# A change to a kernel

A Trainium2 kernel in raw Bass. Each change is traced through the code before it is run; then its result is given, and at the end why.

## The inputs

From the reference program:

~~~python
D_MODEL = 2048
BATCH = 1
SEQ = 256
DEPTH = 1
DEC_BATCH = 8
DEC_SEQ = 8
PAST_LEN = 2048
PAGE_SIZE = 128
N_HEADS = 16
HEAD_DIM = 64
N_KV = 4
GROUP = N_HEADS // N_KV
CMP_LEN = 32
CMP_STRIDE = 16
SEL_BLOCK = 64
SEL_TOP = 16
WINDOW = 512
Q_CHUNK = 64
WIN_QBLK = 128
SSM_WIDTH = D_MODEL // 2
SSM_GROUP = 16
SSM_NGROUPS = SSM_WIDTH // SSM_GROUP
SSM_STATE = 64
D_FF = ((-(-8 * D_MODEL // 3)) + 255) // 256 * 256
Q_COLS = N_HEADS * HEAD_DIM
KV_COLS = N_KV * HEAD_DIM
IN_COLS = Q_COLS + 6 * KV_COLS + 3 * N_HEADS + SSM_WIDTH + 2 * D_MODEL
EPS = 1e-6
NEG = -1e30
FORCE_SCORE = 1e4
kernel_name = 'nsa_s5_gated_hybrid_step'
~~~

The reference program's inputs, by name, type and shape:

~~~text
x_prompt: float32 [1, 256, 2048]
x_sample: float32 [8, 8, 2048]
cache_kv: float32 [1, 160, 128, 4, 4, 64]
state_win: float32 [1, 8, 512, 2, 4, 64]
state_ssm_re: float32 [1, 8, 64, 64]
state_ssm_im: float32 [1, 8, 64, 64]
page_table: int32 [8, 16]
g_mix: float32 [1, 2048]
w_in: float32 [1, 2048, 7728]
w_cmp_pe: float32 [1, 2, 32, 64]
w_cmp_pool: float32 [1, 2, 32]
w_cmp_phi: float32 [1, 2, 64, 64]
w_attn_out: float32 [1, 1024, 2048]
ssm_lam_re: float32 [1, 64, 64]
ssm_lam_im: float32 [1, 64, 64]
ssm_log_dt: float32 [1, 64]
ssm_b_re: float32 [1, 64, 64, 16]
ssm_b_im: float32 [1, 64, 64, 16]
ssm_c_re: float32 [1, 64, 16, 64]
ssm_c_im: float32 [1, 64, 16, 64]
ssm_d: float32 [1, 1024]
w_glu: float32 [1, 1024, 4096]
w_out: float32 [1, 2048, 2048]
g_ffn: float32 [1, 2048]
w_gate: float32 [1, 2048, 5632]
w_up: float32 [1, 2048, 5632]
w_down: float32 [1, 5632, 2048]
g_final: float32 [2048]
~~~

## The kernel

This version passes the check below. Parts that the changes do not touch are left out, as marked.

~~~python
from contextlib import ExitStack, contextmanager
import numpy as np
import concourse.bass as bass
from concourse import mybir
F32 = mybir.dt.float32
F32R = mybir.dt.float32r
I32 = mybir.dt.int32
ALU = mybir.AluOpType
ACT = mybir.ActivationFunctionType
AX_X = mybir.AxisListType.X
P = 128
DM = 2048
SEQ = 256
NB, NQ = 8, 8
NT = SEQ + NB * NQ
KT = DM // P
NH, HD, NKV, GRP = 16, 64, 4, 4
PAST, PAGE = 2048, 128
NPG = PAST // PAGE
WIN = 512
NG, NS, CH = 64, 64, 16
SSMW = NG * CH
DFF = 5632
FT = DFF // P
L = 8
NCH = NT // L
NPC = SEQ // L
GH = NG // 2
EPS = 1e-6
BIG = 1e30
FORCED = 1e4
NC_P = 15
NC_S = 127
NBLK = 33
SC = 0.125
C_Q, C_KV, C_GT, C_U, C_MG = 0, 1024, 2560, 2608, 3632
TWO_PI_HI = 6.28125
TWO_PI_LO = float(np.float32(2 * np.pi - 6.28125))
MAGIC = 12582912.0
def slope(h):
    return float(2.0 ** (-8.0 * (h + 1) / NH))
def small_constants():
    r = np.arange(P)
    parts = {}
    parts["ident"] = np.eye(P)
    parts["same"] = ((r[:, None] // 32 == r[None, :] // 32) & (r[:, None] % 8 == r[None, :] % 8))
    k = np.arange(SEQ)
    d = 128 + r[:, None] - k[None, :]
    parts["half"] = r[:, None] // 64 == np.arange(2)[None, :]
    parts["distp"] = np.where(d >= 0, d, BIG)
    end = np.arange(NC_P) * 16 + 31
    bias, valid = [], []
    for qt in range(2):
        q = qt * 128 + r
        dist = q[:, None] - end[None, :]
        ok = dist >= 0
        valid.append(ok)
        for h in range(NH):
            bias.append(np.where(ok, -np.float32(slope(h)) * dist, -BIG))
    parts["biascp"] = np.concatenate(bias, 1)
    parts["validcp"] = np.concatenate(valid, 1)
    c = np.arange(P) * 16
    s = np.arange(NBLK) * 64
    parts["overlap"] = (c[:, None] < s[None, :] + 64) & (c[:, None] + 31 >= s[None, :])
    m = np.zeros((P, 3, P))
    for br in range(3):
        for h in range(NH):
            m[br * NH + h, br, h * 8:h * 8 + 8] = 1
    parts["gatesel"] = m.reshape(P, -1)
    parts["qmask"] = r[:, None] % 8 == np.arange(8)[None, :]
    parts["submask"] = r[:, None] // 16 == np.arange(8)[None, :]
    parts["chandiag"] = r[:, None] % 16 == np.arange(16)[None, :]
    h, q = r // 8, r % 8
    sl = np.array([slope(x) for x in h], np.float32)[:, None]
    parts["biascs"] = -sl * (2048 + q[:, None] - (np.arange(NC_S) * 16 + 31)[None, :]).astype(np.float32)
    at, cols = {}, 0
    for name, a in parts.items():
        at[name] = (cols, cols + a.shape[1])
        cols += a.shape[1]
    return np.concatenate([np.asarray(a, np.float32) for a in parts.values()], 1), at
def key_biases():
    r = np.arange(P)
    q = r % 8
    sl = np.array([slope(x) for x in r // 8], np.float32)[:, None]
    d = 2048 + q[:, None] - np.arange(PAST + NQ)[None, :]
    sel = np.where(d >= 0, -sl * d.astype(np.float32), -BIG)
    d = 512 + q[:, None] - np.arange(WIN + NQ)[None, :]
    win = np.where((d >= 0) & (d < WIN), -sl * d.astype(np.float32), -BIG)
    pages = sel[:, :PAST].reshape(P, 4, 4, PAGE).transpose(0, 2, 1, 3).reshape(P, PAST)
    return np.concatenate([pages, sel[:, PAST:], win], 1).astype(np.float32)
_, CAT = small_constants()
CW = max(b for _, b in CAT.values())
def build(nc, ins, outs):
    (x_prompt, x_sample, cache_kv, state_win, h0_re, h0_im, page_table, g_mix, w_in, w_pe, w_pool, w_phi,
     w_ao, lam_re, lam_im, log_dt, b_re, b_im, c_re, c_im, ssm_d, w_glu, w_out, g_ffn, w_gate, w_up,
     w_down, g_final, consts, kbias) = ins
    (y_prompt, y_sample, kvr_prompt, win_prompt, sre_prompt, sim_prompt, kvr_sample, win_sample,
     sre_sample, sim_sample) = outs
# ... lines 99 to 105 stand in the diff
                sems[name] = nc.alloc_semaphore(name if name.startswith(lasting) else f"{name}_{blocks[0]}")
# ... lines 107 to 117 stand in the diff
        cst = sb("cst", [P, CW])
        ones = sb("ones", [P, P])
        xT = sb("xT", [P, KT, NT])
        oT = sb("oT", [P, 8, NT])
        ysT = sb("ysT", [P, 8, NT])
        gcol = sb("gcol", [P, 48])
        gN = sb("gN", [P, 2, 48])
        gS = sb("gS", [P, 3, NB])
        poolw = sb("poolw", [P, 2, 2, 8])
        pec = sb("pec", [P, 2])
        phi = sb("phi", [P, 2, P])
        pw = sb("pw", [P, 2, 64])
        ks = sb("ks", [P, 4, NB * NQ])
        rstd = sb("rstd", [P, NT])
        rcol = sb("rcol", [P, 3])
        ssum = sb("ssum", [P, 3, 2])
        sq = sb("sq", [P, 2, NT])
        ptab = sb("ptab", [P, NB * NPG], I32)
        kept = ctx.enter_context(ExitStack())
        raw, w_hi, w_lo = [], [], []
        place = {}
        def open_weights(stack, name):
            for s in range(2):
                for slots, kind, dt in ((raw, "raw", F32), (w_hi, "hi", F32R), (w_lo, "lo", F32R)):
                    slots[s:s + 1] = [stack.enter_context(nc.sbuf_tensor(f"{name}_{kind}{s}", [P, KT * P], dt))]
        def open_arena(stack, name):
            left = nc.sbuf_bytes_remaining
            size = (left() if callable(left) else left) // 4 - 16
            place["size"] = size
            place["arena"] = stack.enter_context(nc.sbuf_tensor(name, [P, size], F32))
        def C(name, rows=P):
            a, b = CAT[name]
            return cst[0:rows, a:b]
        def scratch(region=None, size=None):
            if region is None:
                region, size = place["arena"][:, :], place["size"]
            at = [0]
            def take(width):
                a = at[0]
                at[0] += width
                assert at[0] <= size, at[0]
                return region[:, a:a + width]
            return take
        ident = C("ident")
        x_dram = nc.dram_tensor("x_scratch", [P, KT, NT], F32).ap()
        sg_dram = nc.dram_tensor("gate_scratch", [P, 32, NT], F32).ap()
        y_dram = nc.dram_tensor("y_scratch", [NT, SSMW], F32).ap()
        steps_before = [0]
        dmas_before = [0]
        class Job:
            def __init__(self, n, kt, columns, dmas=1, joined=False, wide=1):
                self.n, self.kt, self.columns, self.dmas, self.joined = n, kt, columns, dmas, joined
                self.wide, self.width = wide, wide * P
                self.base, self.landed = steps_before[0], dmas_before[0]
                steps_before[0] += n
                dmas_before[0] += n * dmas * 16
        def load_tile(eng, job, i, s, slot_queue=None):
            eng.wait_ge(S(f"split_ready{s}"), i + (job.base + 1))
            slot = raw[s][:, 0:job.kt * job.width].rearrange("p (k c) -> p k c", k=job.kt)
            views = job.columns(i, s)
            w = job.width // len(views)
            for n, v in enumerate(views):
                eng.dma_start(slot[:, :, n * w:(n + 1) * w], v.rearrange("(k p) c -> p k c", p=P)).then_inc(S(f"raw_landed{s}"), 16)
        def stream(sp, job):
            with sp.Fori(0, job.n) as i:
                for s in range(2):
                    load_tile(sp, job, i, s)
        def round_tile(act, job, i, s):
            act.wait_ge(S(f"raw_landed{s}"), i * (16 * job.dmas) + (job.landed + 16 * job.dmas))
            act.wait_ge(S(f"tile_full{s}"), i + (job.base + 1))
            nc.scalar.copy(w_hi[s][:, 0:job.kt * job.width], raw[s][:, 0:job.kt * job.width]).then_inc(S(f"hi_ready{s}"), 1)
        def rest_tile(dve, job, i, s):
            dve.wait_ge(S(f"hi_ready{s}"), i + (job.base + 1))
            nc.vector.tensor_tensor(w_lo[s][:, 0:job.kt * job.width], raw[s][:, 0:job.kt * job.width],
                                    w_hi[s][:, 0:job.kt * job.width].bitcast(F32),
                                    ALU.subtract).then_inc(S(f"split_ready{s}"), 1)
        def multiply(pe, job, i, s, hi, lo, k0=0, each=None, last=None, own=None, sides=None):
            sides = sides or range(job.wide)
            if 0 in sides:
                pe.wait_ge(S(f"split_ready{s}"), i + (job.base + 2))
            if 0 in sides and not (job.joined and s) and own is None:
                pe.wait_ge(S(f"bank_free{s}"), i + (job.base + 1))
            for side in sides:
                bank = PS[0 if job.joined else own if own is not None else s * job.wide + side]
# ... lines 202 to 254 left out
        def q_job_columns(gp):
            return lambda i, s: [w_in[:, bass.ds(i * 2 * HD + (8 * gp + 4 * half + s) * HD, HD)] for half in range(2)]
# ... lines 257 to 317 left out
        with program() as block:
            @block.sync
# ... lines 320 to 348 left out
            @block.gpsimd
# ... lines 350 to 371 left out
            @block.tensor
            def _(pe):
# ... lines 374 to 401 left out
                multiply(pe, job_q[0], 1, 0, actr[:, 0], actr[:, 1], own=2)
# ... lines 403 to 407 left out
                multiply(pe, job_q[0], 1, 1, actr[:, 0], actr[:, 1], own=3)
# ... lines 409 to 415 left out
                for br in range(3):
                    sel = C("gatesel", 48)[:, br * P:(br + 1) * P]
# ... lines 418 to 423 left out
            @block.scalar
# ... lines 425 to 474 left out
            @block.vector
            def _(dve):
# ... lines 477 to 510 left out
                def scale_in(job, dst, t0, by, own=False):
                    def read(i, s):
                        full(dve, job, i, s)
                        V.tensor_tensor(dst[:, bass.ds(i * 2 + (t0 + s), 1), :].rearrange("p a n -> p (a n)"), PS[2 * i + s if own else s][:, 0:NT],
# ... lines 515 to 528 left out
                first = scale_in(job_q[0], qT, 0, rstdq, own=True)
# ... lines 530 to 539 left out
                for br in range(3):
                    V.tensor_tensor(sq[:, 0, br * 64:(br + 1) * 64].rearrange("p (b q) -> p b q", q=NQ),
                                    PS[5][:, br * 64:(br + 1) * 64].rearrange("p (b q) -> p b q", q=NQ),
                                    C("qmask").unsqueeze(1).broadcast_to([P, NB, NQ]), ALU.mult).then_inc(S("gs_masked"), 1)
                dve.wait_ge(S("gs_masked"), 3)
                V.tensor_reduce(gS[:, :, :], sq[:, 0, 0:192].rearrange("p (r b q) -> p r b q", r=3, q=NQ), AX_X, ALU.add)\
# ... lines 546 to 548 left out
                V.tensor_tensor(poolw[:, :, :, :], pcol.unsqueeze(3).broadcast_to([P, 2, 2, 8]),
                                C("submask").unsqueeze(1).unsqueeze(1).broadcast_to([P, 2, 2, 8]), ALU.mult).then_inc(S("poolw_ready"), 1)
# ... lines 551 to 669 left out
        with program() as block:
            @block.sync
# ... lines 672 to 698 left out
            @block.gpsimd
            def _(pool):
# ... lines 701 to 705 left out
                for part in range(NPART):
                    if part:
                        pool.wait_ge(S("g_diag"), part)
                    for h in range(2):
                        nc.gpsimd.tensor_tensor(dI[0:CH, h], C("chandiag", CH).unsqueeze(1).broadcast_to([CH, PG, CH]),
                                                dcol[0:CH, h, part * PG:(part + 1) * PG].unsqueeze(2).broadcast_to([CH, PG, CH]),
# ... lines 712 to 715 left out
            @block.tensor
# ... lines 717 to 815 left out
            @block.scalar
# ... lines 817 to 882 left out
            @block.vector
            def _(dve):
# ... lines 885 to 890 left out
                V.tensor_copy(lamn[0:GH, 2, :].rearrange("p (h s) -> p h s", h=2),
                              ldn[0:GH, :].unsqueeze(2).broadcast_to([GH, 2, 64])).then_inc(S("ldt_rows"), 1)
# ... lines 893 to 927 left out
                for k in (1, 2, 4):
                    a, ks = [pw4[:, t, 0:k, :] for t in range(4)], slice(1, k + 1)
                    top_r, top_i = (PK[:, r, k, :].unsqueeze(1).broadcast_to([P, k, GH]) for r in range(2))
# ... lines 931 to 943 left out
                def make_b(gs):
                    n = gs.stop - gs.start
                    fr, fi = (tp[:, 14 + r, gs].unsqueeze(2).broadcast_to([P, n, CH]) for r in range(2))
# ... lines 947 to 955 left out
                def spread_pair(m):
                    v = m % 2
                    bb = Bb[:, :, m, :].unsqueeze(2).broadcast_to([P, 2, L, CH])
                    rk = [RK[:, r, m, :].unsqueeze(1).unsqueeze(3).broadcast_to([P, 2, L, CH]) for r in range(2)]
# ... lines 960 to 968 left out
                def make_q(part):
                    gs = slice(part * PG, (part + 1) * PG)
                    def spread(table):
                        return table[:, :, gs].rearrange("p k g -> p g k").unsqueeze(3).broadcast_to([P, PG, 9, CH])
                    def rows(r):
                        return Ct[:, r, gs, :].unsqueeze(2).broadcast_to([P, PG, 9, CH])
# ... lines 975 to 998 left out
                a8r = PK[:, 0, L, :].unsqueeze(1).broadcast_to([P, 2, GH])
# ... lines 1000 to 1014 left out
                pr, npi, pi = (x[:, L, :].unsqueeze(1).broadcast_to([P, NB, GH]) for x in (PK[:, 0], NPI, PK[:, 1]))
# ... lines 1016 to 1043 left out
        take = scratch()
        PTs = [take(4 * SEQ).rearrange("p (b h q) -> p b h q", b=2, h=4) for _ in range(2)]
        oacc = take(2 * 1024).rearrange("p (t h d) -> p t h d", t=2, h=NH)
        ot = [take(256).rearrange("p (h d) -> p h d", h=4) for _ in range(2)]
        nmx, rs, wgt = (take(64).rearrange("p (n h) -> p n h", h=4) for _ in range(3))
        pl = take(2 * 2 * 16).rearrange("p (a c) -> p a c", a=4)
        Gp = take(4 * 32).rearrange("p (a c) -> p a c", a=4)
        Gr = take(2 * P).rearrange("p (g n c) -> p g n c", g=2, n=4)
        kcT = take(32).rearrange("p (g c) -> p g c", g=2)
        Vbd = take(4 * 256).rearrange("p (g n d) -> p g n d", g=4, n=4)
        cm, cs_, cw = (take(NH) for _ in range(3))
        Sc = take(NH * NC_P).rearrange("p (h c) -> p h c", h=NH)
        work = [(qt, br, g) for qt in range(2) for br in range(2) for g in range(NKV)]
        NW = len(work)
        kv_turns = [(t, c) for t in range(3) for c in (0, 1, 2)]
        gates = gates_p
        EARLY_AT = 4
        QP, RQ = 4, 4
        NQUAD = NPG // QP
        EARLY = 2 * QP
        x_flat, ys_flat = (buf[:, :, :].rearrange("p k n -> p (k n)") for buf in (xT, ysT))
        qst = [ys_flat[:, b * 128:(b + 1) * 128].rearrange("p (g r) -> p g r", g=2) for b in range(NB)]
        wns = [x_flat[:, v * 2048:(v + 1) * 2048].rearrange("p (t n) -> p t n", t=4) for v in range(2)]
        vnews = [x_flat[:, 4096 + v * 512:4096 + (v + 1) * 512].rearrange("p (a n) -> p a n", a=2) for v in range(2)]
        n_pool = cache_kv.shape[1]
        page_rows = cache_kv[0].rearrange("n t a g d -> n t (a g d)")
        def load_page(sp, dst, n, landed):
            b, q, j = n // NPG, n // QP % NQUAD, n % QP
            n = b * NPG + j * NQUAD + q
            at = sp.value_load(ptab[0:1, n:n + 1], min_val=0, max_val=n_pool - 1)
            sp.dma_start(dst, page_rows[bass.ds(at, 1), :, :].rearrange("o t n -> (o t) n")).then_inc(S(landed), 16)
        def load_recent_keys(sp, m, landed):
            sp.dma_start(wns[m % 2], state_win[0, m].rearrange("(t p) a g d -> p t (a g d)", p=P)).then_inc(S(landed), 16)
        def load_new(sp, m, landed):
            sp.dma_start(vnews[m % 2][0:NQ, 0, :], kvr_sample[0, m, :, 3].rearrange("t g d -> t (g d)")).then_inc(S(landed), 16)
            sp.dma_start(vnews[m % 2][0:NQ, 1, :], win_sample[0, m, WIN - NQ:WIN, 1].rearrange("t g d -> t (g d)")).then_inc(S(landed), 16)
        with program() as block:
            @block.sync
            def _(sp):
                sp.dma_start(ptab[0:1, :], page_table.rearrange("b g -> (b g)").rearrange("(o n) -> o n", o=1)).then_inc(S("ptab_landed"), 16)
                sp.wait_ge(S("turned_dve"), 5)
                sp.wait_ge(S("turned_act"), 4)
                for t in range(2):
                    sp.dma_start(kvr_prompt[0, 0, t * P:(t + 1) * P].rearrange("t a g d -> t (a g d)"),
                                 kvp[:, t, 0:1024]).then_inc(S("kv_stored"), 16)
                    sp.dma_start(win_prompt[0, 0, t * P:(t + 1) * P].rearrange("t a g d -> t (a g d)"),
                                 kvp[:, t, 1024:1536]).then_inc(S("kv_stored"), 16)
                sp.dma_start(kvr_sample[0].rearrange("b t a g d -> (b t) (a g d)"), kvp[0:64, 2, 0:1024]).then_inc(S("kv_stored"), 16)
                for b in range(NB):
                    sp.dma_start(win_sample[0, b, WIN - NQ:WIN].rearrange("t a g d -> t (a g d)"),
                                 kvp[b * NQ:(b + 1) * NQ, 2, 1024:1536]).then_inc(S("kv_stored"), 16)
                for b in range(NB):
                    sp.wait_ge(S("o_full"), 2 * b + 1)
                    sp.dma_start(win_sample[0, b, 0:WIN - NQ].rearrange("t a g d -> t (a g d)"),
                                 state_win[0, b, NQ:WIN].rearrange("t a g d -> t (a g d)")).then_inc(S("stored"), 16)
                    if b == EARLY_AT:
                        sp.wait_ge(S("ptab_landed"), 16)
                        sp.wait_ge(S("w_used"), gates.n)
                        for n in range(EARLY):
                            q, j = n // QP, n % QP
                            load_page(sp, early[:, ((1 - q) * QP + j) * 1024:((1 - q) * QP + j + 1) * 1024], n, f"early_quad{q}")
                        sp.dma_start(early[:, 8192:10240], kbias[:, 0:PAST]).then_inc(S("early_bias"), 16)
                        sp.wait_ge(S("kv_stored"), 13 * 16)
                        for m in range(2):
                            load_recent_keys(sp, m, f"early_recent{m}")
                            load_new(sp, m, f"early_recent{m}")
                sp.wait_ge(S("kv_stored"), 13 * 16)
            @block.gpsimd
            def _(pool):
                nc.gpsimd.memset(Gp, 0.0).then_inc(S("pads_zero"), 1)
                nc.gpsimd.memset(Vbd, 0.0).then_inc(S("pads_zero"), 1)
                nc.gpsimd.memset(Pc, 0.0).then_inc(S("pads_zero"), 1)
                nc.gpsimd.tensor_copy(ks[:, 0:2, :], kvT[:, 4:6, SEQ:NT]).then_inc(S("qs_ready"), 1)
                nc.gpsimd.tensor_copy(ks[:, 2:4, :], kvT[:, 8:10, SEQ:NT]).then_inc(S("qs_ready"), 1)
                nc.gpsimd.memset(pw[:, :, 0:31], 0.0)
                nc.gpsimd.memset(pw[:, :, 40:64], 0.0)
                nc.gpsimd.tensor_copy(pw[:, :, 31:32], poolw[:, :, 1, 0:1])
                nc.gpsimd.tensor_copy(pw[:, :, 39:40], poolw[:, :, 0, 7:8])
                nc.gpsimd.tensor_tensor(pw[:, :, 32:39], poolw[:, :, 0, 0:7], poolw[:, :, 1, 1:8], ALU.add)
                for b in range(NB):
# ... lines 1124 to 1130 stand in the diff
                    act.wait_ge(S(f"y_stored{b}"), 32 * (NPART // 2))
                for n, (t, c) in enumerate(kv_turns):
                    if n % 2:
                        act.wait_ge(S("turn_full"), n + 1)
                        nc.scalar.copy(kvp[0:TOK[t], t, c * 512:(c + 1) * 512], PS[4 + n % 4][0:TOK[t], :]).then_inc(S("turned_act"), 1)
                D = dense_act(act, gates)
                D()
                D()
                act.wait_ge(S("pads_zero"), 3)
                act.wait_ge(S("ppool_ready"), 1)
                nc.scalar.activation(Gp[:, :, 0:NC_P], pl[:, :, 0:NC_P], ACT.Gelu_apprx_tanh).then_inc(S("pgelu_ready"), 1)
                D()
                for qt in range(2):
                    act.wait_ge(S("pc_shifted"), qt + 1)
                    nc.scalar.activation(Sc, Sc, ACT.Exp).then_inc(S("pc_exp"), 1)
                    D()
                    act.wait_ge(S("pct_full"), qt + 1)
                    nc.scalar.copy(PcT, PS[7][:, :]).then_inc(S("pct_copied"), 1)
                for n in range(NW + 1):
                    if n < NW:
                        KE = P * (work[n][0] + 1)
                        act.wait_ge(S("pmax_ready"), n + 1)
                        for h in range(4):
                            ins = nc.scalar.activation(Sb[n % 2][:, h, 0:KE], Sb[n % 2][:, h, 0:KE], ACT.Exp,
                                                       bias=nmx[:, n, h:h + 1], accum_out=rs[:, n, h:h + 1])
                        ins.then_inc(S("p_ready"), 1)
                        D()
                    if n >= 1:
                        m = n - 1
                        act.wait_ge(S("pt_full"), m + 1)
                        if m == 0:
                            act.wait_ge(S("stored"), 6 * 16)
                        if m >= 2:
                            act.wait_ge(S("o_full"), m - 1)
                        for kb in range(work[m][0] + 1):
                            ins = nc.scalar.copy(PTs[m % 2][:, kb].rearrange("p h q -> p (h q)"), PS[4 + kb][:, :])
                        ins.then_inc(S("pt_copied"), 1)
                end_act(act, gates)
            @block.tensor
            def _(pe):
                for n, (t, c) in enumerate(kv_turns):
                    if n >= 4:
                        pe.wait_ge(S(("turned_dve", "turned_act")[n % 2]), n // 2 - 1)
                    for j in range(4):
                        tr = nc.tensor.transpose(PS[4 + n % 4][0:TOK[t], j * P:(j + 1) * P], kvT[:, 4 * c + j, t * P:t * P + TOK[t]], ident)
                    tr.then_inc(S("turn_full"), 1)
                D = dense_pe(pe, gates)
                pe.wait_ge(S("turned_dve"), 5)
                pe.wait_ge(S("turned_act"), 4)
                for t in range(2):
                    for a in range(4):
                        mm = pe.matmul(PS[6][:, a * 32:(a + 1) * 32].rearrange("p (m t n) -> p m t n", m=2, t=2)[:, :, t, :],
                                       kvp[:, t, a * P:(a + 1) * P], poolw[:, a // 2].rearrange("p m n -> p (m n)"), start=True, stop=True)
                mm.then_inc(S("ppool_full"), 1)
                D()
                D()
                pe.wait_ge(S("pgr_ready"), 1)
                for g in range(2):
                    pe.matmul(PS[7][:, g * 16:g * 16 + NC_P], phi[:, 0, :], Gp[:, g, 0:NC_P], start=True, stop=True)
                for g in range(2):
                    mm = pe.matmul(PS[7][:, 64 + g * P:64 + (g + 1) * P], Gr[:, g].rearrange("p n c -> p (n c)"), phi[:, 1, :], start=True, stop=True)
                mm.then_inc(S("pcv_full"), 1)
                D()
                pe.wait_ge(S("pcv_copied"), 1)
                for qt in range(2):
                    for h in range(NH):
                        g, n = h // 4, h % 4
                        a = (g % 2) * 64
                        mm = pe.matmul(PS[(6, 2)[g % 2]][:, h * 32:h * 32 + NC_P], qT[a:a + 64, (g // 2) * 4 + n, qt * P:(qt + 1) * P],
                                       kcT[a:a + 64, g // 2, 0:NC_P], start=True, stop=True)
                    mm.then_inc(S("pcs_full"), 1)
                    D()
                    pe.wait_ge(S("pc_ready"), qt + 1)
                    for g in range(4):
                        tr = nc.tensor.transpose(PS[7][:, g * P:(g + 1) * P], Pc[:, 4 * g:4 * g + 4, :].rearrange("p h c -> p (h c)"), ident)
                    tr.then_inc(S("pct_full"), 1)
                    pe.wait_ge(S("pct_copied"), qt + 1)
                    if qt:
                        pe.wait_ge(S("pco_done"), qt)
                    for g in range(4):
# ... lines 1211 to 1256 left out
            @block.vector
            def _(dve):
# ... lines 1259 to 1281 left out
                V.tensor_copy(Gr, Gp[:, 2:4, :].unsqueeze(2).broadcast_to([P, 2, 4, 32])).then_inc(S("pgr_ready"), 1)
# ... lines 1283 to 1288 left out
                for qt in range(2):
                    dve.wait_ge(S("pcs_full"), qt + 1)
                    bias = C("biascp")[:, qt * 240:(qt + 1) * 240].rearrange("p (h c) -> p h c", h=NH)
                    valid = C("validcp")[:, qt * NC_P:(qt + 1) * NC_P].unsqueeze(1).broadcast_to([P, NH, NC_P])
# ... lines 1293 to 1299 left out
                    V.tensor_tensor(Sc, Sc, cm.unsqueeze(2).broadcast_to([P, NH, NC_P]), ALU.subtract).then_inc(S("pc_shifted"), 1)
# ... lines 1301 to 1309 left out
                    for b in range(2):
                        ins = V.tensor_tensor(oacc[:, qt, 8 * b:8 * b + 8, :], PS[4 + b][:, :].rearrange("p (h d) -> p h d", h=8),
                                              cw[:, 8 * b:8 * b + 8].unsqueeze(2).broadcast_to([P, 8, 64]), ALU.mult)
                    ins.then_inc(S("pco_done"), 1)
                dve.wait_ge(S("pco_done"), 2)
                for n in range(NW + 2):
                    if n < NW:
# ... lines 1317 to 1321 left out
                        for h in range(4):
                            ins = V.scalar_tensor_tensor(out=Sb[n % 2][:, h, 0:KE], in0=C("distp")[:, SEQ - KE:SEQ], scalar=-slope(4 * g + h),
# ... lines 1324 to 1328 left out
                    if n >= 2:
# ... lines 1330 to 1335 left out
                        link(V.tensor_tensor(ot[m % 2], PS[6 + m % 2][:, 0:256].rearrange("p (h d) -> p h d", h=4),
                                             wgt[:, m, :].unsqueeze(2).broadcast_to([P, 4, 64]), ALU.mult))
# ... lines 1338 to 1365 left out
        Ss2 = take(PAST + NQ)
        Vss = [take(NPG * 256).rearrange("p (g n) -> p g n", g=NPG) for _ in range(2)]
        PT2 = [take(512) for _ in range(2)]
        Ss = [take(PAST + NQ) for _ in range(2)] + [Ss2]
        Sws = [take(WIN + NQ) for _ in range(2)]
        pq = take(512)
        take_ys(NB * 2 * 64)
        kbw = take(WIN + 2 * NQ)
# ... lines 1374 to 1436 left out
        with program() as block:
            @block.sync
            def _(sp):
# ... lines 1440 to 1447 left out
                def load_window(m, half, landed):
                    sp.dma_start(wns[m % 2][:, :, 256 * half:256 * (half + 1)],
                                 state_win[0, m, :, half].rearrange("(t p) g d -> p t (g d)", p=P)).then_inc(S(landed), 16)
# ... lines 1451 to 1459 left out
                sp.dma_start(kbw, kbias[:, PAST:PAST + WIN + 2 * NQ]).then_inc(S("kb_landed"), 16)
# ... lines 1461 to 1494 left out
            @block.gpsimd
# ... lines 1496 to 1533 left out
            @block.tensor
            def _(pe):
# ... lines 1536 to 1580 left out
                def turn_p(k, n):
# ... lines 1582 to 1587 left out
                    else:
                        nc.tensor.transpose(bank[0:NQ, 0:P], Ss[k % 3][:, PAST:PAST + NQ], ident)
                        tr = nc.tensor.transpose(bank[0:NQ, P:2 * P], Sws[k % 2][:, WIN:WIN + NQ], ident)
                    tr.then_inc(S("turned"), 1)
                def times_v(m, k):
# ... lines 1593 to 1599 left out
                    for br in ((0,) if k < 4 else (1,) if k == 4 else (0, 1)):
                        out = PS[5][:, br * 64:(br + 1) * 64]
                        for j in range(4 if k < 5 else 1):
                            for g in range(NKV):
# ... lines 1604 to 1607 left out
                                else:
                                    w = PT2[k % 2][0:NQ, br * P + 32 * g:br * P + 32 * (g + 1)]
                                    x = vnews[m % 2][0:NQ, br, g * 64:(g + 1) * 64]
# ... lines 1611 to 1644 left out
                def recent_scores(m):
# ... lines 1646 to 1651 left out
                    for br in range(2):
                        for g in range(2):
                            mm = pe.matmul(bank[g * 64:(g + 1) * 64, br * NQ:(br + 1) * NQ], qst[m][:, g, :],
                                           ks[:, 2 * br + g, m * NQ:(m + 1) * NQ], start=True, stop=True)
                    mm.then_inc(S("score_full"), 1)
                def compressed_values(m):
# ... lines 1658 to 1661 left out
                    mm = pe.matmul(PS[4][:, 320:320 + NBLK], pcT[0:NC_S, :], C("overlap", NC_S), start=True, stop=True)
                    mm.then_inc(S("oc_full"), 1)
                def group_sum(m):
                    pe.wait_ge(S("imp_copied"), m + 1)
                    pe.matmul(PS[4][:, 384:384 + NBLK], C("same"), imp0, start=True, stop=True).then_inc(S("impsum_full"), 1)
# ... lines 1667 to 1817 left out
            @block.scalar
            def _(act):
# ... lines 1820 to 1830 left out
                def copy_p(k, n):
# ... lines 1832 to 1836 left out
                    else:
                        nc.scalar.copy(PT2[n % 2][0:NQ, 0:256], bank[0:NQ, 0:256]).then_inc(S("turn_copied"), 1)
# ... lines 1839 to 1847 left out
                def copy_od(k):
                    act.wait_ge(S("odT_full"), k + 1)
                    for h in range(2):
                        ins = nc.scalar.copy(oT[h * 64:(h + 1) * 64, :, k * NQ + SEQ:k * NQ + SEQ + NQ],
                                             PS[5][h * 64:(h + 1) * 64, P:2 * P].rearrange("p (t h q) -> p t h q", h=2, q=NQ)[:, :, h, :])
# ... lines 1853 to 2047 left out
            @block.vector
            def _(dve):
# ... lines 2050 to 2071 left out
                def compressed_max(m):
                    dve.wait_ge(S("cs_full"), m + 1)
                    link(V.tensor_tensor(Pcs, PS[4][:, 0:NC_S], C("biascs"), ALU.add))
# ... lines 2075 to 2080 left out
                def keep_recent(m):
# ... lines 2082 to 2086 left out
                    V.tensor_tensor(Sws[m % 2][:, 0:WIN], bank[:, :], kbw[:, NQ:NQ + WIN], ALU.add).then_inc(S("score_read"), 1)
                    bank = scored("new", m, 0)
                    V.tensor_tensor(Ss[m % 3][:, PAST:PAST + NQ], bank[:, 0:NQ], kbw[:, 0:NQ], ALU.add)
                    V.tensor_tensor(Sws[m % 2][:, WIN:WIN + NQ], bank[:, NQ:2 * NQ], kbw[:, NQ + WIN:], ALU.add).then_inc(S("score_read"), 1)
# ... lines 2091 to 2096 left out
                def choose(m):
# ... lines 2098 to 2113 left out
                    blocks = Ss[m % 3][:, 0:PAST].rearrange("p (s k) -> p s k", k=64)
                    V.tensor_tensor(blocks, blocks, msk[:, 0:32].unsqueeze(2).broadcast_to([P, 32, 64]), ALU.add).then_inc(S("masked"), 1)
# ... lines 2116 to 2295 left out
_OUTS = [(1, SEQ, DM), (NB, NQ, DM), (1, 1, SEQ, 4, NKV, HD), (1, 1, SEQ, 2, NKV, HD), (1, 1, NG, NS), (1, 1, NG, NS),
         (1, NB, NQ, 4, NKV, HD), (1, NB, WIN, 2, NKV, HD), (1, NB, NG, NS), (1, NB, NG, NS)]
# ... lines 2298 to 2314 left out
~~~

## The check

Each version is built for the chip and then run in the instruction-level simulator with its race detector on. The run must end, and the outputs must be finite and agree with the reference within bounds. A version can fail by a data race, a semaphore race, a deadlock, NaN or inf, wrong values, a read of memory that it has not written, or a refusal by the build. The simulator fills memory that was never written with NaN and refuses most reads of bytes that still belong to an earlier tile. The race detector takes semaphore waits and drains, with what follows from them, as order. Queue order serves between TensorE's matmuls and transposes, except in the row-tile case below; on another engine it does not order a compute instruction's write after an earlier compute instruction's read, whatever the distance. It also counts as data races, when nothing orders them, two engines on one PSUM bank and 32-partition quadrant, reads included; two matmuls from different row tiles of one tiling mode into one bank and quadrant; and two Pool instructions in which different Q7 cores both read or both write the same 16 partitions, the cores being counted from each operand's start partition. A wait on an engine's compute instruction covers its earlier compute instructions. Most reads of SBUF or PSUM bytes last written under another tensor's name are refused, padding included.

## Change 1, to the kernel above

~~~diff
--- before.py
+++ after.py
@@ -99,7 +99,7 @@
     with ExitStack() as ctx:
         def sb(name, shape, dt=F32):
             return ctx.enter_context(nc.sbuf_tensor(name, shape, dt))
-        sems, blocks = {}, [0]
+        sems, blocks, used = {}, [0], []
         lasting = ("raw_landed", "hi_ready", "split_ready", "tile_full", "bank_free", "stored", "y_stored", "x_spilled", "half_early", "sg_out", "early_")
         def S(name):
             if name not in sems:
@@ -107,11 +107,13 @@
             return sems[name]
         @contextmanager
         def program():
-            with nc.Block() as block:
+            with nc.Block(no_gpsimd_drain=True) as block:
                 yield block
             own = [n for n in sems if not n.startswith(lasting)]
-            nc.clear_and_free_semaphores([sems.pop(n) for n in own])
-            nc.all_engine_barrier()
+            used.extend(sems.pop(n) for n in own)
+            if blocks[0] == 1:
+                nc.clear_and_free_semaphores(used)
+                nc.all_engine_barrier(sem_only=True)
             blocks[0] += 1
         PS = [ctx.enter_context(nc.psum_tensor(f"bank{i}", [P, 512], F32)) for i in range(8)]
         ctx.enter_context(nc.allow_non_contiguous_dma(reason="small parameter tables"))
@@ -1124,7 +1126,8 @@
                     for g in range(2):
                         nc.gpsimd.tensor_tensor(qst[b][:, g, :].rearrange("p (h n q) -> p h n q", h=2, n=4),
                                                 qT[:, 4 * g:4 * g + 4, SEQ + b * NQ:SEQ + (b + 1) * NQ].unsqueeze(1).broadcast_to([P, 2, 4, NQ]),
-                                                C("half").unsqueeze(2).unsqueeze(3).broadcast_to([P, 2, 4, NQ]), ALU.mult)
+                                                C("half").unsqueeze(2).unsqueeze(3).broadcast_to([P, 2, 4, NQ]), ALU.mult).then_inc(S("queries_staged"), 1)
+                pool.wait_ge(S("queries_staged"), 2 * NB)
             @block.scalar
             def _(act):
                 for b in range(2):
~~~

### Trace

1. Hunks in diff order.
 - Line 102: a Python list `used` joins `sems` and `blocks`.
 - Lines 110-116: `nc.Block()` becomes `nc.Block(no_gpsimd_drain=True)`. Each program's non-lasting semaphores are popped from `sems` into `used`. `nc.clear_and_free_semaphores(used)` and `nc.all_engine_barrier(sem_only=True)` are issued only when `blocks[0] == 1`.
 - Line 1127: the Pool `tensor_tensor` writing `qst[b][:, g, :]` (bytes of `ysT`) gains `.then_inc(S("queries_staged"), 1)`, and after the loop comes `pool.wait_ge(S("queries_staged"), 2 * NB)`.

2. The program counter by hand. `blocks[0]` starts at 0 and is raised after the test.
 - Program 0 (with `job_q`): test 0 == 1 is false, so nothing is cleared.
 - Program 1 (with `dI`, `make_q`): test is true, so the names of programs 0 and 1 are cleared and freed together.
 - Program 2 (prompt attention, with `qst`): false.
 - Program 3 (sample attention): false.
 - Any later program is also false, so the clear happens exactly once. `used` is not emptied, but no second clear reads it.

3. Can a semaphore carry an old count into a later program? `S` allocates `name if name.startswith(lasting) else f"{name}_{blocks[0]}"`, and `own` is popped at each program's end. A name used in programs 0 and 1 therefore becomes two separate allocations, with suffixes `_0` and `_1`. Program 1 cannot receive an id of program 0, since program 0's ids are not yet freed. Program 2 may receive freed ids, and those were cleared first. Waits written from zero, such as `S("turned_dve"), 5`, still start from zero. Ids of programs 2 and 3 are never freed, so they cannot be reused.

4. Does the number of live semaphores still fit? The Trainium skill gives 256 hardware semaphores per core. Lasting names seen: `raw_landed`, `hi_ready`, `split_ready`, `tile_full`, `bank_free` in two each, plus `stored`, `y_stored0/1`, `x_spilled`, `half_early`, `sg_out`, and the `early_` ones, about 20. Program 2's printed names (`ptab_landed`, `turned_dve`, `turned_act`, `kv_stored`, `o_full`, `w_used`, `pads_zero`, `qs_ready`, `turn_full`, `ppool_full`, `pcs_full` and so on) come to about 35. The peaks are lasting + programs 0 and 1, and lasting + program 2 onward. An exact total cannot be formed, because many naming lines are left out. At the printed density either sum stays below the 256 on the core, of which some are reserved, and the single clear splits the run in two.

5. Is the clear ordered after every wait and increment on the ids it clears? It stands after program 1's block exit. The four drained engines have finished their compute increments there. Pool is the exception, as its drain is gone. Pool's own waits, such as `pool.wait_ge(S("g_diag"), part)`, precede its arrival at the exit in its instruction stream. At the exit a Pool increment could still be outstanding only if no engine, Pool included, had waited for it. The printed Pool work of program 1 writes `dI[0:CH, h]`, and its increments and consumers are in lines left out. The shape of the loop, a production per `part` gated by `g_diag`, indicates that `g_diag` rises once the matching consumption is done. Program 0's Pool body is left out altogether. No printed line of programs 0 and 1 shows an unawaited Pool increment.

6. Do DMA increments gain a hazard? Names of program 0 are cleared later than before, and names of program 1 at the same place as before. Names of programs 2 and 3 are not cleared at all. `kv_stored` is waited to 13*16 at the end of program 2: 2*2 + 1 + 8 = 13 transfers, which agrees. Deferring a clear cannot make an increment meet it sooner.

7. The barrier after the clear is `sem_only=True`. Which work could cross it? Compute of programs 0 and 1 on the drained engines is already finished at the block exit, and a semaphore-only rendezvous still holds every engine until the clear has passed. Between programs 0 and 1, and 2 and 3, the second barrier is gone, but there is no clear to protect. What remains is the exit of the block itself, whose code is not printed; the option removes the Pool drain only, by its name.

8. Pool data across exits, program 2. Pool writes `Gp`, `Vbd`, `Pc` with `pads_zero`, `ks` with `qs_ready`, then `pw` by two memsets, two copies and a `tensor_tensor`, none with an increment, then 16 writes of `qst`. Program 3's PE reads `qst[m][:, g, :]` and `ks`. Without the Pool drain, would the tail race with it? The new increment fires 8 * 2 = 16 times and the wait asks for 2 * NB = 16, so Pool does not reach the exit until all 16 have completed on all eight cores.

9. Does that wait cover `pw`, which has no increment? By the check's rule, a wait on an engine's compute instruction covers its earlier compute instructions, so the five `pw` instructions, standing before the `qst` loop, are covered. Their columns 0:31, 31, 32:39, 39 and 40:64 are disjoint.

10. Can the new wait hang? The 16 instructions need no later event: Pool is in order and the loop holds no other wait. `queries_staged` becomes `queries_staged_2`, fresh at zero, and only these instructions raise it. Each increment is 1, a legal compute step. All 16 start at partition 0 with 128 partitions, so core k keeps its own 16 and no cross-core conflict appears. `qst` regions are 128 columns per `b`, 8 * 128 = 1024 columns of `ysT`, with no overlap.

11. Pool reads of program 2 against later writers: `qT`, `kvT`, `poolw` and `cst` are read before the wait passes, so a program 3 writer that overlays `qT` or `kvT` is ordered through the exit too.

12. Program 3's Pool body and what follows it are left out (lines 1496-1533 and 2116-2295). Whether its last instructions are awaited by another engine cannot be read, so nothing is concluded from them.

13. Forecast. No printed line fails. The riskiest access is program 3's PE read of `qst`, closed by `pool.wait_ge(S("queries_staged"), 2 * NB)`. The residual risk is an unawaited Pool tail in programs 0, 1 or 3, giving a data race or a semaphore race at the clear. A pass is the likelier result.

Verdict before the run: it passes the check (chance of passing: 77 in 100).

### Result

The version passed the check. It also gave the right result on a Trainium2 chip.

## Why change 1 passed

A near version failed with a data race:

~~~text
RaceCondition: Single-core race (core 0)
READ(pw) without proper synchronization with prior op WRITE(pw) which is Pool instruction #119, but this READ is only synchronized with Pool instructions through #115.
Prior Instruction I-5165 :  PL Memset out=[dt.float32@pw_set+40:[[128, 128], [64, 2], [1, 24]]] mode=Const constant=0 
Current Instruction I-9084 :  PE Matmult out=[dt.float32@bank0_set:[[512, 32], [1, 256]]] in=[dt.float32@early_set+4096:[[10240, 128], [1, 256]], dt.float32@pw_set+32:[[128, 128], [1, 32]]] start_tensor_calc=True stop_tensor_calc=False tile_size=(128, 32) tile_position=(0, 0) 
Prior Instruction Traceback:
  File
~~~

From that version to this one:

~~~diff
--- before.py
+++ after.py
@@ -1127,5 +1127,6 @@
                         nc.gpsimd.tensor_tensor(qst[b][:, g, :].rearrange("p (h n q) -> p h n q", h=2, n=4),
                                                 qT[:, 4 * g:4 * g + 4, SEQ + b * NQ:SEQ + (b + 1) * NQ].unsqueeze(1).broadcast_to([P, 2, 4, NQ]),
-                                                C("half").unsqueeze(2).unsqueeze(3).broadcast_to([P, 2, 4, NQ]), ALU.mult)
+                                                C("half").unsqueeze(2).unsqueeze(3).broadcast_to([P, 2, 4, NQ]), ALU.mult).then_inc(S("queries_staged"), 1)
+                pool.wait_ge(S("queries_staged"), 2 * NB)
             @block.scalar
             def _(act):
~~~

The riskiest spot is the Pool tail of the prompt-attention program. Five instructions build `pw` with no increment, and sixteen then fill `qst`. `no_gpsimd_drain=True` takes away the Pool drain at the block's exit, and in this program the clear and the all-engine barrier no longer follow it, since `blocks[0] == 1` is false there. In the kernel before, `nc.Block()` and `nc.all_engine_barrier()` stood behind these writes.

The near version kept the new block exit but lacked the increment and the wait. The message names the pair: Pool's memset of `pw_set+40`, which is `pw[:, :, 40:64]`, and a TensorE matmul reading `pw_set+32`. That read was synchronized only through Pool instruction #115, while the memset is #119. Likely #115 is the `Pc` memset, four instructions earlier in the printed order.

Here each of the 8 * 2 = 16 `qst` writes raises `queries_staged`, and `pool.wait_ge(S("queries_staged"), 2 * NB)` asks for 16. The check's rule is that a wait on an engine's compute instruction covers its earlier compute instructions, so the `pw` instructions are covered before Pool reaches the exit. The Trainium skill's GPSIMD page says a Pool instruction's completion gates whatever waits on its semaphore; program order alone does not order the cores.

The trace in hindsight. The forecast was right. Steps 8 and 9 decided it: 16 increments against a wait of 16, and the earlier `pw` instructions covered by the same wait. No step that bears on the verdict is proved false. Step 13 names PE's read of `qst` as the riskiest access, whereas the near version's message names `pw`; step 9 had already closed that one. Step 5 rested on a guess about how program 1's `dI` work is consumed, and program 0's Pool body is left out. Step 12 left the sample program's Pool body open, and step 4's semaphore total was only an estimate. Its "about 35" for program 2's printed names is too high: the printed lines name 27 that are not lasting, which leaves its conclusion unchanged. The pass in the simulator settles these for the check, and the chip's right result is a separate finding.

To carry over. When a block's Pool drain and the barrier after it are removed, list the Pool instructions at the block's tail that no awaited increment announces, and check that a wait on a later Pool compute instruction, or an explicit drain, covers them before the next block reads their bytes.
